# A change to a kernel

A Trainium2 kernel in raw Bass. Each change is traced through the code before it is run; then its result is given, and at the end why.

## The inputs

From the reference program:

~~~python
D_MODEL = 1024
BATCH = 1
SEQ = 512
DEPTH = 1
MEM_LEN = 256
FOX_HEADS = 8
FOX_HEAD_DIM = 64
DSA_HEADS = 8
DSA_HEAD_DIM = 64
IDX_HEADS = 8
IDX_DIM = 64
MEM_HEADS = 4
MEM_HEAD_DIM = 128
BRANCH_WIDTH = 512
N_BRANCHES = 3
D_FF = 2816
ROPE_THETA = 10000.0
Q_BLOCK = 128
TOPK_MAX = 256
EPS = 1e-6
SPLIT_SIZES = (
    BRANCH_WIDTH, BRANCH_WIDTH, BRANCH_WIDTH,
    FOX_HEADS,
    BRANCH_WIDTH, DSA_HEAD_DIM, DSA_HEAD_DIM,
    IDX_HEADS * IDX_DIM, IDX_DIM, IDX_HEADS,
    BRANCH_WIDTH,
    N_BRANCHES * D_MODEL,
)
SPLIT_POINTS = tuple(int(v) for v in np.cumsum(SPLIT_SIZES)[:-1])
D_IN = int(sum(SPLIT_SIZES))
HEAD_DIM = 64
N_HEADS_A = 8
N_KV_A = 2
N_HEADS_B = 8
N_KV_B = 2
WIDTH_A = N_HEADS_A * HEAD_DIM
WIDTH_B = N_HEADS_B * HEAD_DIM
MIX_WIDTH = WIDTH_A + WIDTH_B
WINDOW = 128
GRID_W = 64
D_FF_2 = ((8 * D_MODEL + 3 * 256 - 1) // (3 * 256)) * 256
IN_COLS = (N_HEADS_A + 2 * N_KV_A + N_HEADS_B + 2 * N_KV_B) * HEAD_DIM
def setup_inputs(seed=0):
    out = dict(first_inputs(seed))
    for name, value in second_inputs(seed + 1).items():
        if name != "x":
            out[name + "_2"] = value
    return out
def setup_inputs(seed=0):
    import zlib
    import numpy as np
    out = dict(_drawn_inputs(seed))
    spreads = {}
    factors = {'ffn1_norm': 3.6,
     'mix_norm': 3.261,
     'mem_norm': 8.0,
     'fox_q_norm': 8.0,
     'fox_k_norm': 8.0,
     'dsa_q_norm': 8.0,
     'dsa_k_norm': 8.0,
     'mem_q_norm': 8.0,
     'mem_k_norm': 8.0,
     'ffn2_norm': 5.041,
     'sink_b_2': 64.0,
     'norm_mix_pre_2': 7.77,
     'q_norm_a_2': 8.0,
     'k_norm_a_2': 8.0,
     'group_norm_a_2': 8.0,
     'group_norm_b_2': 8.0,
     'norm_mix_post_2': 8.0,
     'norm_ffn_pre_2': 8.0,
     'norm_ffn_post_2': 8.0}
    for name, (base, spread) in spreads.items():
        noise = np.random.default_rng([zlib.crc32(name.encode()), seed]).standard_normal(out[name].shape)
        drawn = base * np.exp(spread * noise) if base else spread * noise
        out[name] = __import__('jax').numpy.asarray(drawn.astype(out[name].dtype))
    for name, factor in factors.items():
        out[name] = (out[name] * factor).astype(out[name].dtype)
    return out
~~~

## The kernel

This version passes the check below. Parts that the changes do not touch are left out, as marked.

~~~python
from contextlib import ExitStack
import concourse.bass as bass
from concourse import mybir
ALU = mybir.AluOpType
ACT = mybir.ActivationFunctionType
AX = mybir.AxisListType
F32 = mybir.dt.float32
F32R = mybir.dt.float32r
I32 = mybir.dt.int32
P = 128
D = 1024
S = 512
# ... lines 13 to 15 left out
KC = D // P
# ... lines 17 to 33 left out
(G_F1, G_MIX, G_MEM, G_F2, G_PRE2, G_GN, G_POST2, G_FPRE2, G_FPOST2) = range(0, 72, 8)
G_FQ, G_FK, G_DQ, G_DK, G_MQ, G_MK, G_QA, G_KA, G_BF = range(72, 81)
N_GAIN = 82
C_ID, C_ONE, C_BLK, C_ROT, C_CAUSAL, C_UP, C_LOW, C_FREQ, C_SIGN = (
# ... lines 38 to 56 left out
def two_blocks(nc, t, out):
    ctx = ExitStack()
    with ctx:
# ... lines 60 to 67 left out
                n *= s
            return n
        def place(name, shape, dt=F32):
            a = top[0]
            top[0] += (size(shape) + 31) // 32 * 32
            return at(name, shape, a, dt)
        raw = place("raw", [P, RAW, D])
        w_hi = place("w_hi", [P, SPL, D], F32R)
        w_lo = place("w_lo", [P, SPL, D], F32R)
        hT = place("hT", [P, KC, S])
        const = place("const", [P, N_CONST + 2])
        ident_r = place("ident_r", [P, P], F32R)
        masks_r = place("masks_r", [P, 3, P], F32R)
        gain = place("gain", [P, N_GAIN + 2])
        cos1 = place("cos1", [P, S])
        sin1 = place("sin1", [P, S])
        iw_tok = place("iw_tok", [P, TT, HEADS])
        ones_r = place("ones_r", [P, P], F32R)
        zero_r = place("zero_r", [P, P], F32R)
        rowmax = place("rowmax", [P, 2, TT])
# ... lines 88 to 93 stand in the diff
        W = [work[:, i, :] for i in range(10)]
        shift = at("shift", [P, 2, S], work_at + 5 * 2048, F32R)
        den, sink_e, inverse, prob = W[3], W[2], W[4], W[7:10]
        ident = const[:, C_ID:C_ID + P]
        ones = const[:, C_ONE:C_ONE + P]
        blk64 = const[:, C_BLK:C_BLK + P]
        rot = const[:, C_ROT:C_ROT + P]
        base = top[0]
        u_at = base
        u_hi = at("u_hi", [P, KC, S], u_at, F32R)
        u_lo = at("u_lo", [P, KC, S], u_at + 16384, F32R)
        o_at = u_at + 32768
        x_at = o_at + 24576
        s_at = x_at + 24576
        assert s_at + 49152 <= nc.sbuf_usable_end, (s_at + 49152, nc.sbuf_usable_end)
        a_at = o_at
        x_tok = at("x_tok", [P, TT, D], a_at)
        gain_rows = at("gain_rows", [N_GAIN, P], a_at + 16384)
        pos_i = at("pos_i", [P, S], a_at + FT * 4096, I32)
        hid_hi = at("hid_hi", [P, FT, S], a_at, F32R)
# ... lines 114 to 189 left out
        mo = at("mo", [P, KC, S], a_at + 16384)
        out_tok = at("out_tok", [P, 2, D], a_at)
        c_dram = nc.dram_tensor("forget_sums", (2, HEADS, S), F32, kind="Internal").ap()
# ... lines 193 to 206 left out
        n_sq, n_acc, n_std, n_rec, n_t, n_hi, n_lo = (
# ... lines 208 to 233 left out
        def _(sp):
# ... lines 235 to 246 left out
            def panel(u, slot, w, a):
                unit(u, slot, raw_as(slot, KC), cols(w, a))
# ... lines 249 to 254 left out
            def ffn(u0, gate, up, down):
                def four(i):
                    for k in range(4):
                        panel(u0 + 4 * i + k, (u0 + k) % RAW, (gate, up)[k % 2], (2 * i + k // 2) * P)
# ... lines 259 to 281 left out
            with sp.Fori(0, 4) as i:
                for k, (w, a) in enumerate(((w_in, MQ), (kv, 0), (kv, BW), (w_in, IQ))):
                    panel(U_MEM + 4 * i + k, (U_MEM + k) % RAW, w, a + i * P)
            with sp.Fori(0, 4) as i:
                for k, a in enumerate((FQ, FK, FV, DQ)):
                    panel(U_FOX + 4 * i + k, (U_FOX + k) % RAW, w_in, a + i * P)
            with sp.Fori(0, 6) as i:
                for k in range(4):
                    panel(U_GATE + 4 * i + k, (U_GATE + k) % RAW, w_in, GT + (4 * i + k) * P)
            for mp in range(4):
                for place, n in enumerate(BRANCH_ORDER):
                    k = 3 * mp + place
                    slot = (U_BR + k) % RAW
                    unit(U_BR + k, slot, raw_as(slot, 4), cols(t["w_branch"][0, n], mp * 2 * P, 2 * P))
            def w_out(u0, w):
                with sp.Fori(0, 2) as i:
                    for k in range(4):
                        panel(u0 + 4 * i + k, (u0 + k) % RAW, w, (4 * i + k) * P)
# ... lines 300 to 302 left out
            for p in range(12):
                slot = (U_B2 + p) % RAW
                j, ab = p // 2 - 1, p % 2
                if j < 0 or j == 4:
                    panel(U_B2 + p, slot, w2, (KA, KB, VA, VB)[p % 2 + 2 * (j == 4)])
# ... lines 308 to 312 left out
                sp.wait_ge(split_ready, U_WO2 + m - RAW + 1)
                for ab in range(2):
                    for e in range(2):
                        rows = t["w_out_2"][0][512 * ab + 256 * e:512 * ab + 256 * (e + 1), m * P:(m + 1) * P]
                        sp.dma_start(raw_as(slot, KC)[HALVES[e], 4 * ab:4 * ab + 4, :],
                                     rows.rearrange("(j r) n -> r j n", r=HD)).then_inc(raw_loaded[slot], 16)
            ffn(U_GU3, t["w_gate_2"][0], t["w_up_2"][0], t["w_down_2"][0])
            for i in range(TT):
                sp.wait_ge(o_ready_a, i + 1)
                sp.wait_ge(o_ready_b, i + 1)
                sp.dma_start(out[0, i * P:(i + 1) * P, :], out_tok[:, i % 2, :]).then_inc(stored[i % 2], 16)
            for s in stored:
                sp.wait_ge(s, 16 * TT // 2)
        N_F1, N_MIX, N_MEM, N_F2, N_PRE, N_GRP, N_POST, N_FPRE, N_FPOST = range(9)
        SCALED = {N_MIX: 0, N_MEM: 1, N_GRP: 2, N_POST: 3, N_FPOST: 4}
        SPLITS = {N_F1: 0, N_MIX: 1, N_MEM: 2, N_F2: 3, N_PRE: 4, N_GRP: 5, N_FPRE: 6}
        H_PREP, H_MEM, H_FOX, H_DQ, H_B2 = 0, 1, 9, 17, 21
        R_PREP, R_IQ, R_DQ, R_B2 = 0, 2, 6, 10
        RR_PREP, RR_MEM, RR_FOX, RR_B2 = 0, 2, 6, 10
        S_MEM, S_FOX, S_IDX, S_DSA, S_B2 = 0, 12, 24, 29, 35
        VR_PREP, VR_MEM, VR_FOX, VR_B2 = 0, 1, 5, 9
        VT_MEM, VT_FOX, VT_DSA, VT_B2 = 0, 4, 8, 9
        A_MEM, A_FOX, A_DSA, A_B2 = (0, 0, 0, 0, 0), (16, 8, 8, 4, 4), (48, 40, 40, 12, 8), (80, 72, 72, 20, 12)
        def done_before(base, per, i):
            return tuple(a + b * i for a, b in zip(base, per))
        def causal(qt):
            return 0, qt + 1
        def window(qt):
            return max(0, qt - 1), min(TT, qt + 2)
        def whole(qt):
            return 0, TT
        def memory(qt):
            return 0, MT
        def q_blocks(keys, kb):
            q = [i for i in range(TT) if keys(i)[0] <= kb < keys(i)[1]]
            return q[0], q[-1] + 1
        def pair(st, keys, q=None, extra=None, extra_t=None, sinks=None):
            return [{"st": st, "keys": keys, "q": q or (st[f"q{e}h"], st[f"q{e}l"]), "k": (st[f"k{e}h"], st[f"k{e}l"]),
                     "rows": HALVES[e], "den": HALVES[1 - e], "v": slice(e * HD, e * HD + P), "e": e,
                     "extra": extra, "extra_t": extra_t,
                     "sink": sinks + 4 * e if sinks is not None else None} for e in range(2)]
        def group(heads):
            return 1 if heads[0]["den"] is None else 2
        def steps_of(heads):
            steps = []
            n = 0
# ... lines 359 to 413 left out
        SUM_BANK = 4
# ... lines 415 to 482 left out
        def _(pe):
# ... lines 484 to 495 left out
            def panel(u, slot, b, rhs, before=None):
                unit_mm(u, bank[b], rhs[0], rhs[1], per=(slot,), before=before)
            def amid(c0, *steps):
                def before(c):
                    if c == c0:
                        for step in steps:
                            step()
                return before
            U = (u_hi, u_lo)
            def sum_chunk(ni, c, b, n=S, per=KC):
                pe.wait_ge(n_sq, ni * KC + c + 1)
                pe.matmul(bank[b][:, 0:n], ones, W[c % 2][:, 0:n], start=(c % per == 0),
                          stop=(c % per == per - 1)).then_inc(n_acc, 1)
            def sum_total(ni, b):
                pe.wait_ge(n_acc, ni * KC + KC - 1)
                pe.matmul(bank[b][:], ones, W[3], start=True, stop=True).then_inc(n_acc, 1)
            def norm_sum(ni, n=S, groups=1):
                per = KC // groups
                for c in range(KC):
                    sum_chunk(ni, c, c // per, n, per)
            def norm_wait(ni):
                def before(c):
                    pe.wait_ge(n_lo, SPLITS[ni] * KC + c + 1)
                return before
            def ffn(fi, u0, ni):
                def two(it, first):
                    for k in range(2):
                        f = 2 * it + k
                        u = u0 + 4 * it + 2 * k
                        if not first:
# ... lines 526 to 532 stand in the diff
                        panel(u + 1, 1, 2 * k + 1, U)
                two(0, True)
                with pe.Fori(1, FT // 2) as it:
                    two(it, False)
                d0 = u0 + 2 * FT
                def down(j, slot, start, stop):
                    pe.wait_ge(split_ready, d0 + j + 1)
                    pe.wait_ge(f_lo, fi * FT + j + 1)
                    for m in (4, 5, 6, 7, 0, 1, 2, 3):
                        if start and m == 0:
                            pe.wait_ge(f_up, fi * FT + FT)
                        wh = w_hi[:, slot, m * P:(m + 1) * P]
                        wl = w_lo[:, slot, m * P:(m + 1) * P]
                        pe.matmul(bank[m][:], wh, hid_hi[:, j, :], start=start, stop=False)
                        pe.matmul(bank[m][:], wh, hid_lo[:, j, :], start=False, stop=False)
                        last = pe.matmul(bank[m][:], wl, hid_hi[:, j, :], start=False, stop=stop)
                    last.then_inc(unit_done, 1)
                down(0, 0, True, False)
                down(1, 1, False, False)
                with pe.Fori(1, FT // 2 - 1) as it:
# ... lines 553 to 582 left out
            def attend(done, heads, part="all", hooks={}):
                s0, t0, b0, h0 = done[:4]
                steps = steps_of(heads)
                def scores(h, qt):
# ... lines 587 to 595 left out
                    sums = [(job["q"][0][:, q], job["k"][0][:, k], 0, (hi - lo) * P)]
                    if job["extra"]:
                        sums += job["extra"](job["e"], qt, lo, hi)
                    for i, (lhs, rhs, c0, c1) in enumerate(sums):
                        last = pe.matmul(o[:, c0:c1], lhs, rhs, start=i == 0, stop=i == len(sums) - 1)
# ... lines 601 to 677 left out
            ffn(0, U_GU1, N_F1)
            norm_sum(N_MIX)
            for k in range(4):
                pe.wait_ge(n_std, N_MIX + 1)
                panel(U_PREP + k, k % SPL, k, U, norm_wait(N_MIX) if k == 0 else None)
# ... lines 683 to 701 left out
            def mem_head(i, second, first):
                u, h = U_MEM + 4 * i, H_MEM + 2 * i
                panel(u, 0, 2, U)
                def sum_q():
                    if second:
                        pe.wait_ge(h_std, h - 1)
                    head_sum(h, 6, W[0], ones)
                def km_hook(c):
                    if first:
                        norm_wait(N_MEM)(c)
# ... lines 712 to 714 left out
                def sum_k():
                    if second:
                        pe.wait_ge(h_std, h)
                    head_sum(h + 1, 7, W[2], ones, MEM)
                unit_mm(u + 2, bank[4], m_hi, m_lo, n=MEM, per=(0,), before=amid(6, sum_k))
# ... lines 720 to 725 left out
                panel(u + 3, 1, 5, U, amid(3, v))
# ... lines 727 to 737 left out
            def fox_pair(i, second):
# ... lines 739 to 742 left out
                panel(u, 0, 2, U)
# ... lines 744 to 747 left out
                panel(u + 1, 1, 3, U, amid(3, sum_q))
# ... lines 749 to 752 left out
                panel(u + 2, 0, 4, U, amid(3, sum_k))
# ... lines 754 to 759 left out
                panel(u + 3, 1, 5, U, amid(3, v))
# ... lines 761 to 768 left out
            def gates(i, first, hooks=(None,) * 4):
                for k in range(4):
                    if not first:
                        pe.wait_ge(g_sig, 4 * i + k - 3)
                    panel(U_GATE + 4 * i + k, k % SPL, 2 + k, U, hooks[k])
# ... lines 774 to 794 left out
            with pe.Fori(2, 6) as i:
                gates(i, False, (None, amid(3, lambda: head_sum(H_DQ + i - 2, 6, W[4], blk64)), None, None))
# ... lines 797 to 828 left out
            def w_out(u0, rhs, r0, before=None, later=None):
                for i in range(2):
                    for k in range(4):
# ... lines 832 to 834 left out
                        panel(u0 + m, k % SPL, k, rhs, before if m == 0 else later(m) if later else None)
# ... lines 836 to 838 left out
            ffn(1, U_GU2, N_F2)
            def mixer_in():
                u = U_B2
                def sum_a(j):
                    if j:
                        pe.wait_ge(h_std, H_B2 + j)
                    head_sum(H_B2 + j, 6, W[7 + 2 * (j % 2)], blk64)
                def turn_b(j):
                    pe.wait_ge(r_raw, RR_B2 + j + 1)
                    if j:
                        pe.wait_ge(r_out, R_B2 + 2 * j - 1)
                    rotate(0, raw_b[:, j % 2, :])
                def turn_a(j):
                    pe.wait_ge(h_out, H_B2 + j + 1)
                    if j:
                        pe.wait_ge(r_out, R_B2 + 2 * j)
                    rotate(7, raw_a[:, j % 3, :])
                def first_key(c):
                    if c == 0:
                        pe.wait_ge(f_out, KC + 3)
                    norm_wait(N_PRE)(c)
                panel(u, 0, 2, U, first_key)
                panel(u + 1, 1, 3, U)
# ... lines 862 to 868 stand in the diff
                    j = p // 2 - 1
                    at_c = {}
                    if p == 4:
                        at_c = {2: lambda: turn_a(0), 4: lambda: sum_a(1), 5: lambda: turn_b(1)}
                    elif p % 2 == 0:
                        at_c = {2: lambda: turn_b(j), 4: lambda: sum_a(j)}
                    else:
                        at_c = {6: lambda: turn_a(j)}
                    if p == 11:
                        at_c[5] = lambda: (pe.wait_ge(r_out, R_B2 + 9), attend(A_B2, b2_heads, part="first"))
                        at_c[7] = lambda: (pe.wait_ge(h_std, H_B2 + 5), values(VR_B2, 6, W[0]))
                    return lambda c: at_c[c]() if c in at_c else None
                for p in range(4, 12):
                    j = (p - 4) // 2
                    if p % 2 == 0:
                        pe.wait_ge(qa_raw, j + 1)
                    else:
                        pe.wait_ge(r_raw, RR_B2 + j + 1)
                    panel(u + p, p % SPL, 2 + p % 4, U, hooks(p))
                attend(A_B2, b2_heads, part="rest", hooks={
# ... lines 889 to 891 left out
            norm_sum(N_GRP, groups=2)
            pe.wait_ge(n_std, N_GRP + 2)
            w_out(U_WO2, U, 8, norm_wait(N_GRP), lambda m: amid(4, lambda: sum_chunk(N_POST, m - 1, SUM_BANK)))
            sum_chunk(N_POST, KC - 1, SUM_BANK)
            pe.wait_ge(n_std, N_POST + 2)
            ffn(2, U_GU3, N_FPRE)
            norm_sum(N_FPOST)
            pe.wait_ge(n_std, N_FPOST + 2)
            pe.wait_ge(x_ready, 3 * KC)
            for i in range(TT):
                if i >= 2:
                    pe.wait_ge(o_ready_a, i - 1)
                    pe.wait_ge(o_ready_b, i - 1)
                for half in range(2):
                    for c in range(4):
                        last = pe.transpose(bank[2 * (i % 2) + half][:, c * P:(c + 1) * P],
                                            hT[:, 4 * half + c, i * P:(i + 1) * P], ident)
                    last.then_inc(ot_done, 1)
        @block.scalar
# ... lines 911 to 922 stand in the diff
                    act.activation(W[2 + g][:, 0:n], bank[b + g][:, 0:n], ACT.Sqrt, scale=groups / D, bias=EPS).then_inc(n_std, 1)
            def norm_hi(ni, dst, n=S):
# ... lines 925 to 938 stand in the diff
                    act.wait_ge(f_gate, fi * FT + f + 1)
                    if not first:
                        act.wait_ge(f_prod, fi * FT + f - 1)
                    act.activation(W[6 + k], W[k], ACT.Silu).then_inc(f_silu, 1)
                def high(f, k):
                    act.wait_ge(f_prod, fi * FT + f + 1)
                    act.activation(hid_hi[:, f, :], W[8 + k], ACT.Copy).then_inc(f_hi, 1)
                def two(it, first):
                    for k in range(2):
                        f = 2 * it + k
                        silu(f, k, first)
                        high(f, k)
                two(0, True)
                with act.Fori(1, FT // 2) as it:
                    two(it, False)
            def head_square(i, u, b, sq, rw, n=S):
                act.wait_ge(unit_done, u + 1)
                act.activation(sq[:, 0:n], bank[b][:, 0:n], ACT.Square).then_inc(h_sq, 1)
                copy(rw[:, 0:n], bank[b][:, 0:n], h_raw)
            def head_std(i, b, sq, width, n=S):
                act.wait_ge(h_sum, i + 1)
                act.activation(sq[:, 0:n], bank[b][:, 0:n], ACT.Sqrt, scale=1.0 / width, bias=EPS).then_inc(h_std, 1)
# ... lines 961 to 966 left out
            def attend(done, heads, put, hooks={}):
                s0, t0, b0, h0, g0 = done
# ... lines 969 to 987 left out
                def output(h):
# ... lines 989 to 992 left out
                    if h % size == 0 and not (isinstance(g0, int) and g0 + h == 0):
                        act.wait_ge(a_rec, g0 + h // size)
# ... lines 995 to 1016 left out
            act.dma_start(x_tok[:], t["x"][0].rearrange("(i p) d -> p i d", p=P)).then_inc(ld_x, 16)
            act.dma_start(const[:, 0:N_CONST], t["const"]).then_inc(ld_const, 16)
            act.wait_ge(gain_zero, 1)
            for row, name in ((G_F1, "ffn1_norm"), (G_MIX, "mix_norm"), (G_MEM, "mem_norm"), (G_F2, "ffn2_norm"),
                              (G_PRE2, "norm_mix_pre_2"), (G_POST2, "norm_mix_post_2"),
                              (G_FPRE2, "norm_ffn_pre_2"), (G_FPOST2, "norm_ffn_post_2")):
                act.dma_start(gain_rows[row:row + KC, :], t[name][0].rearrange("(c p) -> c p", p=P)).then_inc(ld_gain, 16)
            for k, name in enumerate(("group_norm_a_2", "group_norm_b_2")):
                for e in range(2):
                    act.dma_start(gain_rows[G_GN + 4 * k:G_GN + 4 * k + 4, HALVES[e]],
                                  t[name][0, 256 * e:256 * (e + 1)].rearrange("(c p) -> c p", p=HD)).then_inc(ld_gain, 16)
            for row, name in ((G_FQ, "fox_q_norm"), (G_FK, "fox_k_norm"), (G_DQ, "dsa_q_norm"), (G_DK, "dsa_k_norm"),
                              (G_QA, "q_norm_a_2"), (G_KA, "k_norm_a_2")):
                for h in range(2):
                    act.dma_start(gain_rows[row:row + 1, h * HD:(h + 1) * HD], t[name]).then_inc(ld_gain, 16)
            act.dma_start(gain_rows[G_MQ:G_MQ + 1, :], t["mem_q_norm"]).then_inc(ld_gain, 16)
            act.dma_start(gain_rows[G_MK:G_MK + 1, :], t["mem_k_norm"]).then_inc(ld_gain, 16)
            act.dma_start(gain_rows[G_BF:G_BF + 1, 0:HEADS], t["b_forget"]).then_inc(ld_gain, 16)
            act.dma_start(pos_i[:], t["positions"].to_broadcast([P, S])).then_inc(ld_pos, 16)
            act.dma_start(sink[:], t["sink_b_2"].to_broadcast([P, HEADS])).then_inc(ld_sink, 16)
# ... lines 1037 to 1043 stand in the diff
            act.activation(cos1[:], W[1], ACT.Sin).then_inc(trig_a, 1)
            def f_here(fi):
                return lambda c: act.wait_ge(f_out, fi * KC + c + 1)
            squares(N_MIX, hT, f_here(0))
            act.dma_start(m_tok[:], t["mem"][0].rearrange("(i p) d -> p i d", p=P)).then_inc(ld_mem, 16)
            norm_std(N_MIX)
            norm_hi(N_MIX, u_hi)
            act.wait_ge(n_lo, (N_MIX + 1) * KC)
            act.wait_ge(unit_done, U_PREP + 1)
            copy(W[7][0:HD], bank[0][0:HD, :], r_raw)
            raw_copy(U_PREP + 1, 1, W[2])
            head_square(H_PREP, U_PREP + 2, 2, W[0], W[1])
            value_copy(U_PREP + 3, 3, dvT[:])
            head_std(H_PREP, 4, W[0], HD)
            act.wait_ge(iw_t, 1)
            act.activation(iw_tok[:], bank[5][:, 0:TT * HD].rearrange("p (i n) -> p i n", i=TT)[:, :, 32:32 + HEADS],
                           ACT.Copy, scale=float(HEADS ** -0.5 * HD ** -0.5)).then_inc(iw_ready, 1)
            act.wait_ge(fg, 3)
            act.activation(W[9][0:HEADS], W[9][0:HEADS], ACT.Exp).then_inc(fg_a, 1)
            act.wait_ge(fg_a, 1)
# ... lines 1064 to 1118 left out
            with act.Fori(0, 2) as i:
                for k, st in enumerate((fst, fst2)):
                    for e in range(2):
                        r = HALVES[1 - e].start
                        sums = c_dram[:, bass.ds(4 * i + 2 * k + e, 1), :].rearrange("a b n -> a (b n)")
                        act.dma_start(st[f"q{e}h"][r:r + 2, :].bitcast(F32), sums).then_inc(ld_c, 16)
                        act.dma_start(st[f"k{e}h"][r + 2:r + 4, :].bitcast(F32), sums).then_inc(ld_c, 16)
# ... lines 1126 to 1145 left out
            with act.Fori(2, 6) as i:
                act.wait_ge(h_out, H_DQ + i - 2)
                act.activation(W[4], dq[:, bass.ds(i - 2, 1), :].rearrange("p a n -> p (a n)"), ACT.Square).then_inc(h_sq, 1)
# ... lines 1149 to 1168 left out
            gained_hi(N_F2, G_F2, lambda c: act.wait_ge(res, c + 1))
            ffn(1)
            gained_hi(N_PRE, G_PRE2, f_here(1), b=5)
            act.dma_start(tab2[:], t["rope2"]).then_inc(ld_tab, 16)
            def mixer_in():
                def square_a(j):
# ... lines 1175 to 1177 left out
                    act.activation(W[7 + 2 * (j % 2)], raw_a[:, j % 3, :], ACT.Square).then_inc(h_sq, 1)
# ... lines 1179 to 1216 left out
            squares(N_POST, mo, lambda c: act.wait_ge(res, KC + c + 1))
            norm_std(N_POST, b=SUM_BANK)
            gained_hi(N_FPRE, G_FPRE2, lambda c: act.wait_ge(x_ready, KC + c + 1))
# ... lines 1220 to 1228 left out
        def _(dve):
            def norm_recip(std_no, n=S, groups=1):
                for g in range(groups):
                    dve.wait_ge(n_std, std_no + g + 1)
                    dve.reciprocal(W[2 + g][:, 0:n], W[2 + g][:, 0:n]).then_inc(n_rec, 1)
            def norm_split(ni, std_no, src, g0, hi, lo, n=S, groups=1):
                norm_recip(std_no, n, groups)
                per = KC // groups
                def low(c):
                    dve.wait_ge(n_hi, SPLITS[ni] * KC + c + 1)
                    dve.tensor_tensor(lo[:, c, :], W[4 + c % 2][:, 0:n], hi[:, c, :].bitcast(F32),
                                      ALU.subtract).then_inc(n_lo, 1)
                dve.wait_ge(n_rec, std_no + groups)
                for c in range(KC):
                    if c >= 2:
                        dve.wait_ge(n_lo, SPLITS[ni] * KC + c - 1)
                    dve.scalar_tensor_tensor(out=W[4 + c % 2][:, 0:n], in0=src[:, c, :], scalar=gain[:, g0 + c:g0 + c + 1],
                                             in1=W[2 + c // per][:, 0:n], op0=ALU.mult, op1=ALU.mult).then_inc(n_t, 1)
                    if c:
                        low(c - 1)
                low(KC - 1)
            def gained_low(ni, g0, c):
# ... lines 1251 to 1264 stand in the diff
                    for k in range(2):
                        f = 2 * it + k
                        u = u0 + 4 * it + 2 * k
                        if not first:
                            dve.wait_ge(f_lo, fi * FT + f - 1)
                        dve.wait_ge(unit_done, u + 1)
                        dve.tensor_tensor(W[k], bank[2 * k][:], W[2], ALU.mult).then_inc(f_gate, 1)
                        dve.wait_ge(unit_done, u + 2)
                        dve.tensor_tensor(W[4 + k], bank[2 * k + 1][:], W[2], ALU.mult).then_inc(f_up, 1)
                        dve.wait_ge(f_up, fi * FT + f + 1)
                        dve.wait_ge(f_silu, fi * FT + f + 1)
                        dve.tensor_tensor(W[8 + k], W[6 + k], W[4 + k], ALU.mult).then_inc(f_prod, 1)
                        dve.wait_ge(f_hi, fi * FT + f + 1)
                        dve.tensor_tensor(hid_lo[:, f, :], W[8 + k], hid_hi[:, f, :].bitcast(F32),
                                          ALU.subtract).then_inc(f_lo, 1)
                two(0, True)
                with dve.Fori(1, FT // 2) as it:
                    two(it, False)
                if between:
# ... lines 1284 to 1290 left out
            def half_residual(m):
                dve.scalar_tensor_tensor(out=hT[:, m, :], in0=bank[m][:], scalar=0.5, in1=hT[:, m, :],
                                         op0=ALU.mult, op1=ALU.add).then_inc(f_out, 1)
# ... lines 1294 to 1299 left out
            def rope(j, src, b, cos, sin, tmp, dst_):
# ... lines 1301 to 1309 left out
                dve.tensor_tensor(dst_, dst_, tmp, ALU.add).then_inc(r_out, 1)
# ... lines 1311 to 1313 left out
            def attend(done, heads, put, part="all", hooks={}, lows=True):
                s0, t0, b0, h0, g0 = done
# ... lines 1316 to 1345 left out
                def output(g):
                    last = (g + 1) * group(heads) - 1
                    dve.wait_ge(a_o, h0 + last + 1)
                    if last in sunk:
                        k = sunk.index(last) // 2 + 1
                        dve.wait_ge(a_e, t0 + max(x[3] for x in steps if x[0] == last) + 1)
                        dve.tensor_tensor(den, den, sink_e, ALU.add).then_inc(a_den, 1)
                        dve.wait_ge(a_den, k)
                    if g:
                        dve.wait_ge(a_out, g0 + g)
                    dve.reciprocal(inverse, den).then_inc(a_rec, 1)
                    dve.wait_ge(a_rec, g0 + g + 1)
# ... lines 1358 to 1403 left out
            def norm_add(ni, std_no, src, g0, x0, also=None):
                norm_recip(std_no)
                dve.wait_ge(n_rec, std_no + 1)
                def add(c):
                    dve.wait_ge(n_t, SCALED[ni] * KC + c + 1)
                    dve.tensor_tensor(hT[:, c, :], hT[:, c, :], W[4 + c % 2], ALU.add).then_inc(x_ready, 1)
                for c in range(KC):
                    if c >= 2:
                        dve.wait_ge(x_ready, x0 + c - 1)
                    dve.scalar_tensor_tensor(out=W[4 + c % 2], in0=src[:, c, :], scalar=gain[:, g0 + c:g0 + c + 1],
                                             in1=W[2], op0=ALU.mult, op1=ALU.mult).then_inc(n_t, 1)
                    if c:
                        add(c - 1)
                    if c >= 2 and also:
                        also(c - 2)
                add(KC - 1)
                if also:
                    also(KC - 2)
                    also(KC - 1)
            dve.memset(gain_rows[:], 0.0).then_inc(gain_zero, 1)
            for c in range(KC):
                dve.wait_ge(xt_done, c + 1)
                dve.tensor_copy(hT[:, c, :], bank[c][:]).then_inc(x_ready, 1)
            dve.wait_ge(gain_t, 1)
            dve.tensor_copy(gain[:, 0:N_GAIN], bank[1][:, 0:N_GAIN]).then_inc(const_r, 1)
            dve.wait_ge(const_r, 1)
            for g, scale in ((G_FQ, HD ** -0.5), (G_DQ, HD ** -0.5), (G_QA, HD ** -0.5), (G_MQ, P ** -0.5)):
                last = dve.tensor_scalar(gain[:, g:g + 1], bank[1][:, g:g + 1], float(scale), None, ALU.mult)
            last.then_inc(gain_ready, 1)
# ... lines 1433 to 1438 stand in the diff
            dve.memset(zero_r[:].bitcast(F32), 0.0)
            dve.tensor_copy(masks_r[:], const[:, C_CAUSAL:C_CAUSAL + 3 * P].rearrange("p (m n) -> p m n", m=3))
            def angles():
                step = [0]
                def link(ins):
                    step[0] += 1
                    ins.then_inc(trig, 1)
                    dve.wait_ge(trig, step[0])
                ROUND = 12582912.0
                PI = 3.1415925
                TWO_PI = (6.28125, 0.0019350051879882812, 3.0199159819567e-07)
                a, n, m = W[3], W[4], W[5]
                dve.wait_ge(ld_pos, 16)
                link(dve.tensor_copy(a, pos_i[:]))
                link(dve.tensor_scalar(a, a, const[:, C_FREQ:C_FREQ + 1], None, ALU.mult))
                link(dve.tensor_scalar(n, a, 1.0 / 6.283185307179586, ROUND, ALU.mult, ALU.add))
                link(dve.tensor_scalar(n, n, ROUND, None, ALU.subtract))
                link(dve.tensor_scalar(m, a, 1.0 / 6.283185307179586, 0.25, ALU.mult, ALU.add))
                link(dve.tensor_scalar(m, m, ROUND, None, ALU.add))
                link(dve.tensor_scalar(m, m, ROUND, None, ALU.subtract))
                for dst_, turns, quarter in ((W[0], n, 0.0), (W[1], m, 1.5707963267948966)):
                    src = a
                    for part in TWO_PI:
                        link(dve.scalar_tensor_tensor(out=dst_, in0=turns, scalar=-part, in1=src,
                                                      op0=ALU.mult, op1=ALU.add))
                        src = dst_
                    link(dve.tensor_scalar(dst_, dst_, quarter, PI, ALU.add, ALU.min))
# ... lines 1466 to 1469 left out
            ffn(0, U_GU1, N_F1, N_F1, half_residual, angles)
            norm_split(N_MIX, N_MIX, hT, G_MIX, u_hi, u_lo)
# ... lines 1472 to 1474 left out
            dve.tensor_scalar(z, W[7][0:HEADS], gain[0:HEADS, G_BF:G_BF + 1], None, ALU.add).then_inc(fg, 1)
# ... lines 1476 to 1484 left out
            dve.tensor_tensor_scan(e, W[6][0:HEADS], z, 0.0, ALU.mult, ALU.add).then_inc(fg, 1)
# ... lines 1486 to 1529 left out
            def index_pair(i, first):
                for k in range(6):
# ... lines 1532 to 1537 left out
                    else:
                        dve.wait_ge(ix_acc, 6 * i + k - 2)
                        dve.scalar_tensor_tensor(out=sc, in0=W[k % 3][:, 0:n], scalar=weight, in1=sc,
                                                 op0=ALU.mult, op1=ALU.add).then_inc(ix_acc, 1)
# ... lines 1542 to 1545 left out
            for qt in range(1, TT):
                d = score[:, qt, qt * P:(qt + 1) * P]
                dve.tensor_tensor(d, d, const[:, C_CAUSAL:C_CAUSAL + P], ALU.add).then_inc(tk_rep, 1)
# ... lines 1549 to 1580 left out
            for place, n in enumerate(BRANCH_ORDER):
                c = slice(4 * n, 4 * n + 4)
                dve.wait_ge(o_split_hi, place + 1)
                dve.tensor_tensor(o_lo[:, c, :], oT[:, c, :], o_hi[:, c, :].bitcast(F32), ALU.subtract).then_inc(o_split, 1)
            def mixed(mp, first):
                if not first:
                    dve.wait_ge(b_lo, 2 * mp)
                for place, n in enumerate(BRANCH_ORDER):
                    dve.wait_ge(unit_done, U_BR + 3 * mp + place + 1)
                    for half in range(2):
                        dve.tensor_tensor(W[3 * half + n], bank[2 * n + half][:], sig[:, KC * n + 2 * mp + half, :],
                                          ALU.mult).then_inc(b_mul, 1)
                for half in range(2):
                    dve.wait_ge(b_mul, 6 * mp + 5 + half)
                    dve.tensor_tensor(W[3 * half], W[3 * half], W[3 * half + 1], ALU.add).then_inc(b_add, 1)
                for half in range(2):
                    dve.wait_ge(b_add, 4 * mp + 1 + half)
                    dve.tensor_tensor(W[3 * half], W[3 * half], W[3 * half + 2], ALU.add).then_inc(b_add, 1)
                for half in range(2):
                    dve.wait_ge(b_hi, 2 * mp + half + 1)
                    dve.tensor_tensor(mix_lo[:, 2 * mp + half, :], W[3 * half], mix_hi[:, 2 * mp + half, :].bitcast(F32),
                                      ALU.subtract).then_inc(b_lo, 1)
            mixed(0, True)
            with dve.Fori(1, 4) as mp:
                mixed(mp, False)
# ... lines 1606 to 1628 stand in the diff
                    dve.wait_ge(unit_done, U_B2 + 2 * j + 1)
                    if j >= 3:
                        dve.wait_ge(s_lo, S_B2 + 2 * (j - 3) + 2)
                    dve.tensor_tensor(raw_a[:, j % 3, :], bank[2 + 2 * (j % 2)][:], r_all, ALU.mult).then_inc(qa_raw, 1)
                def raw_v_of(e):
                    dve.wait_ge(unit_done, U_B2 + 10 + e + 1)
                    dve.tensor_tensor(W[e], bank[4 + e][:], r_all, ALU.mult).then_inc(v_raw, 1)
                def norm_a(j):
                    head_norm(H_B2 + j, W[7 + 2 * (j % 2)], raw_a[:, j % 3, :], G_KA if j == 0 else G_QA)
                def turn_a(j):
                    x = raw_a[:, j % 3, :]
                    rope(R_B2 + 2 * j + 1, x, 7, tab2[:, 0, :], tab2[:, 1, :], turn_tmp[:], x)
                def turn_b(j):
                    x = raw_b[:, j % 2, :]
                    rope(R_B2 + 2 * j, x, 0, tab2[:, 2, :], tab2[:, 3, :], turn_tmp[:], x)
                def low_a(j):
                    s = S_B2 + (LAST_A if j == 4 else 2 * j + 1)
                    if j == 0:
                        halves_low(s, (ast["k0l"], ast["k1l"]), raw_a[:, 0, :], (ast["k0h"], ast["k1h"]))
                    else:
# ... lines 1649 to 1667 left out
                turn_b(0)
# ... lines 1669 to 1671 left out
                for j in range(1, 5):
                    norm_a(j)
                    if j < 4:
                        raw_a_of(j + 1)
                    else:
                        raw_v_of(0)
                    turn_b(j)
                    low_a(j - 1)
                    dve.wait_ge(h_out, H_B2 + j + 1)
                    if j < 4:
                        turn_a(j)
                        low_b(j)
                def put(r, g):
                    return o2T[r, (g % 2) * 4 + g // 2, :]
                attend(A_B2, b2_heads, put, part="first")
                attend(A_B2, b2_heads, put, part="rest", lows=False, hooks={
                    0: lambda: value_low(S_B2 + V_A, ast, 6), 1: lambda: raw_v_of(1), 2: lambda: turn_a(4),
                    3: lambda: (low_b(4), low_a(4)), 5: lambda: value_low(S_B2 + V_B, bst, 5)})
            mixer_in()
            norm_split(N_GRP, N_GRP, o2T, G_GN, u_hi, u_lo, groups=2)
# ... lines 1692 to 1698 stand in the diff
            norm_add(N_FPOST, N_FPOST + 1, fT, G_FPOST2, 2 * KC)
            for i in range(TT):
                dve.wait_ge(ot_done, 2 * i + 1)
                if i >= 2:
                    dve.wait_ge(stored[i % 2], 16 * (i // 2))
                dve.tensor_copy(out_tok[:, i % 2, 0:512], bank[2 * (i % 2)][:]).then_inc(o_ready_a, 1)
def constants():
    import numpy as np
    c = np.zeros((P, N_CONST), np.float32)
    i = np.arange(P)
    c[:, C_ID:C_ID + P] = np.eye(P)
    c[:, C_ONE:C_ONE + P] = 1.0
    c[:, C_BLK:C_BLK + P] = i[:, None] // HD == i[None, :] // HD
    c[i, C_ROT + (i ^ 32)] = 1.0
    c[:, C_CAUSAL:C_CAUSAL + P] = np.where(i[None, :] > i[:, None], NEG, 0.0)
    c[:, C_UP:C_UP + P] = np.where(i[None, :] > i[:, None], NEG, 0.0)
    c[:, C_LOW:C_LOW + P] = np.where(i[None, :] < i[:, None], NEG, 0.0)
    pairs = np.arange(0, HD, 2, dtype=np.float32) / np.float32(HD)
    freq = np.power(np.float32(10000.0), -pairs).astype(np.float32)
# ... lines 1718 to 1751 left out
~~~

## The check

Each version is built for the chip and then run in the instruction-level simulator with its race detector on. The run must end, and the outputs must be finite and agree with the reference within bounds. A version can fail by a data race, a semaphore race, a deadlock, NaN or inf, wrong values, a read of memory that it has not written, or a refusal by the build. The simulator fills memory that was never written with NaN and refuses most reads of bytes that still belong to an earlier tile.

## Change 1, to the kernel above

~~~diff
--- before.py
+++ after.py
@@ -88,6 +88,7 @@
         negmax = place("negmax", [P, 2, TT])
         sink = place("sink", [P, HEADS])
         best8 = place("best8", [P, TT, 8])
+        root_one = place("root_one", [P, 8])
         top[0] = (top[0] + 63) // 64 * 64
         work_at = top[0]
         work = place("work", [P, 10, S])
@@ -526,7 +527,7 @@
                             pe.wait_ge(f_gate, fi * FT + f - 1)
                         hook = None
                         if first:
-                            hook = amid(2, lambda: sum_total(ni, SUM_BANK)) if k else norm_wait(ni)
+                            hook = amid(7 if ni == N_F1 else 1, lambda: sum_total(ni, SUM_BANK)) if k else norm_wait(ni)
                         panel(u, 0, 2 * k, U, hook)
                         if not first:
                             pe.wait_ge(f_up, fi * FT + f - 1)
@@ -862,7 +863,7 @@
                 def sums():
                     pe.wait_ge(f_out, KC + 6)
                     sum_total(N_PRE, 5)
-                panel(u + 2, 0, 4, U, amid(2, sums, lambda: turn_b(0)))
+                panel(u + 2, 0, 4, U, lambda c: sums() if c == 0 else turn_b(0) if c == 3 else None)
                 pe.wait_ge(n_std, N_PRE + 1)
                 panel(u + 3, 1, 5, U, amid(1, lambda: sum_a(0)))
                 def hooks(p):
@@ -911,12 +912,15 @@
         def _(act):
             def copy(out_, in_, s, **kw):
                 act.activation(out_, in_, ACT.Copy, **kw).then_inc(s, 1)
+            def load_root():
+                act.activation(root_one[:, 0:1], ones[:, 0:1], ACT.Sqrt)
             def squares(ni, src, ready, n=S):
                 for c in range(KC):
                     ready(c)
                     if ni * KC + c >= 2:
                         act.wait_ge(n_acc, ni * KC + c - 1)
                     act.activation(W[c % 2][:, 0:n], src[:, c, :], ACT.Square).then_inc(n_sq, 1)
+                load_root()
             def norm_std(ni, n=S, groups=1, b=0):
                 act.wait_ge(n_acc, ni * KC + KC)
                 for g in range(groups):
@@ -925,14 +929,20 @@
                 for c in range(KC):
                     act.wait_ge(n_t, SCALED[ni] * KC + c + 1)
                     act.activation(dst[:, c, :], W[4 + c % 2][:, 0:n], ACT.Copy).then_inc(n_hi, 1)
-            def gained_hi(ni, g0, ready, b=SUM_BANK):
+            def gained_hi(ni, g0, ready, b=SUM_BANK, eager=True):
+                def square(c):
+                    if c >= 2:
+                        act.wait_ge(n_acc, ni * KC + max(1, c - 2))
+                    act.activation(W[c % 2], hT[:, c, :], ACT.Square).then_inc(n_sq, 1)
                 for c in range(KC):
                     ready(c)
                     act.activation(u_hi[:, c, :], hT[:, c, :], ACT.Identity, scale=gain[:, g0 + c:g0 + c + 1]).then_inc(n_hi, 1)
-                for c in range(KC):
-                    if c >= 2:
-                        act.wait_ge(n_acc, ni * KC + max(1, c - 2))
-                    act.activation(W[c % 2], hT[:, c, :], ACT.Square).then_inc(n_sq, 1)
+                    if eager:
+                        square(c)
+                if not eager:
+                    for c in range(KC):
+                        square(c)
+                load_root()
                 norm_std(ni, b=b)
             def ffn(fi):
                 def silu(f, k, first):
@@ -1037,7 +1047,7 @@
             def x_here(c):
                 act.wait_ge(x_ready, c + 1)
             act.wait_ge(gain_ready, 1)
-            gained_hi(N_F1, G_F1, x_here)
+            gained_hi(N_F1, G_F1, x_here, eager=False)
             ffn(0)
             act.wait_ge(trig, N_ANGLE)
             act.activation(sin1[:], W[0], ACT.Sin).then_inc(trig_a, 1)
@@ -1251,14 +1261,14 @@
                 dve.wait_ge(n_hi, SPLITS[ni] * KC + c + 1)
                 dve.scalar_tensor_tensor(out=u_lo[:, c, :], in0=hT[:, c, :], scalar=gain[:, g0 + c:g0 + c + 1],
                                          in1=u_hi[:, c, :].bitcast(F32), op0=ALU.mult, op1=ALU.subtract).then_inc(n_lo, 1)
-            def add_squares(ni):
-                for c in range(1, KC):
-                    dve.wait_ge(n_sq, ni * KC + c + 1)
-                    if c > 1:
-                        dve.wait_ge(n_acc, ni * KC + c - 1)
-                    dve.tensor_tensor(W[3], W[0] if c == 1 else W[3], W[c % 2], ALU.add).then_inc(n_acc, 1)
+            def add_square(ni, c):
+                if c == 0:
+                    return
+                dve.wait_ge(n_sq, ni * KC + c + 1)
+                if c > 1:
+                    dve.wait_ge(n_acc, ni * KC + c - 1)
+                dve.tensor_tensor(W[3], W[0] if c == 1 else W[3], W[c % 2], ALU.add).then_inc(n_acc, 1)
             def ffn(fi, u0, ni, std_no, finish, between=None):
-                add_squares(ni)
                 norm_recip(std_no)
                 dve.wait_ge(n_rec, std_no + 1)
                 def two(it, first):
@@ -1433,6 +1443,8 @@
             dve.wait_ge(gain_ready, 1)
             for c in range(KC):
                 gained_low(N_F1, G_F1, c)
+            for c in range(KC):
+                add_square(N_F1, c)
             dve.wait_ge(ld_const, 16)
             dve.tensor_copy(ident_r[:], ident)
             dve.tensor_copy(ones_r[:], ones)
@@ -1606,23 +1618,27 @@
             for m in range(KC):
                 dve.wait_ge(unit_done, U_WO + m + 1)
                 dve.tensor_tensor(hT[:, m, :], bank[m % 4][:], hT[:, m, :], ALU.add).then_inc(res, 1)
+                if m:
+                    add_square(N_F2, m - 1)
                 if 1 <= m <= 4:
                     gained_low(N_F2, G_F2, m - 1)
             for c in range(4, KC):
                 gained_low(N_F2, G_F2, c)
+            add_square(N_F2, KC - 1)
             def residual_and_low(m):
                 half_residual(m)
                 if m:
                     gained_low(N_PRE, G_PRE2, m - 1)
             ffn(1, U_GU2, N_F2, N_F2, residual_and_low)
             gained_low(N_PRE, G_PRE2, KC - 1)
+            for c in range(KC):
+                add_square(N_PRE, c)
             value_ones(ast)
             value_ones(bst)
             empty_halves(ast, ("kh", "kl"))
             empty_halves(bst, ("kh", "kl"))
             def mixer_in():
                 r_all = W[2]
-                add_squares(N_PRE)
                 norm_recip(N_PRE)
                 dve.wait_ge(n_rec, N_PRE + 1)
                 def raw_a_of(j):
@@ -1692,7 +1708,7 @@
             for m in range(KC):
                 dve.wait_ge(unit_done, U_WO2 + m + 1)
                 dve.tensor_copy(mo[:, m, :], bank[m % 4][:]).then_inc(res, 1)
-            norm_add(N_POST, N_POST + 1, mo, G_POST2, KC, lambda c: gained_low(N_FPRE, G_FPRE2, c))
+            norm_add(N_POST, N_POST + 1, mo, G_POST2, KC, lambda c: (gained_low(N_FPRE, G_FPRE2, c), add_square(N_FPRE, c)))
             def to_fT(m):
                 dve.tensor_copy(fT[:, m, :], bank[m][:]).then_inc(f_out, 1)
             ffn(2, U_GU3, N_FPRE, N_FPRE + 1, to_fT)
~~~

### Trace

1. Hunks in order.
   - H1: new SBUF tile `root_one` [P, 8], 32 bytes per partition, ahead of `work`.
   - H2: PE `ffn` moves `sum_total(ni, SUM_BANK)` in panel k=1 from chunk 2 to chunk 7 (N_F1) or 1 (other norms); bank 4, W[3], `n_acc`.
   - H3: PE `mixer_in` moves `sums` to chunk 0 and `turn_b(0)` to chunk 3 of panel u+2; bank 5 and bank 0.
   - H4: ACT `load_root`, a Sqrt of `ones[:, 0:1]` into `root_one`, appended to `squares`.
   - H5: ACT `gained_hi` gets `eager=True`, putting each Square right after the same chunk's `u_hi` write; `load_root` before `norm_std`.
   - H6: the N_F1 call passes `eager=False`.
   - H7: DVE `add_squares` becomes `add_square(ni, c)` and leaves `ffn`.
   - H8: DVE N_F1 adds run after the N_F1 `gained_low` loop.
   - H9: DVE N_F2 adds go inside the residual loop; the N_PRE adds come after `ffn(1, ...)` and the last `gained_low`; `add_squares(N_PRE)` leaves `mixer_in`.
   - H10: N_FPRE adds go into the `also` callback of `norm_add`.

2. H1. Growth is at most 64 bytes after the rounding of `top[0]`. RAW, SPL and N_CONST stand in lines left out, so the total cannot be formed and the sum is skipped.

3. H4. Who writes `ones` before the first Sqrt? `act.dma_start(const[:, 0:N_CONST], t["const"])` does. ACT itself waits for `gain_ready`, which DVE raises after `gain_t`. The PE work before that is left out here; the transposes it must make need `ident`, which lies in the same `const` tile. DVE's `dve.wait_ge(ld_const, 16)` comes later, so that line does not close it; the deciding PE lines are unseen. Operands are SBUF to SBUF on ScalarE, which is legal. `root_one` is written repeatedly by one engine and read by nobody; between two of these writes ACT waits for work of DVE that itself follows a wait for the `n_std` raised after the first of them.

4. H2, H6 and H8, norm N_F1 (ni=0). ACT makes all eight `u_hi` chunks first, so `n_hi` reaches 8 with no wait on `n_acc`. DVE's eight `gained_low` calls wait for `n_hi` 1..8 and pass. Then add_square(0,1) waits for `n_sq` 2, gives `n_acc` 1; Square(2) waits for `n_acc` 1; Square(3) for max(1,1)=1; Square(7) for 5. The seventh add gives 7, and PE's `pe.wait_ge(n_acc, ni * KC + KC - 1)` is 7. The chain advances, and `eager=False` is what allows DVE to delay its adds here.

5. Is W[c % 2] safe in the eager order? Square(c) overwrites what add c-2 read; add number j is the j-th increment, so waiting for c-2 is the right count. For c=2, W[0] is read by add 1, and the wait is 1. That closes by `max(1, c - 2)`.

6. H9, N_F2 (ni=3, base 24). ACT: `res` 1, u_hi(0), Square(0); `res` 2, u_hi(1), Square(1); `res` 3, u_hi(2), Square(2) after `n_acc` 25. DVE: m=0 residual; m=1 residual, add_square(0) returns, gained_low(0); m=2 residual, add_square(1) waits for `n_sq` 26, which needs only `res` 2, and gives `n_acc` 25; gained_low(1). At m=5, add_square(4) waits for `n_sq` 29 and `n_acc` 27; Square(4) needs `n_acc` 26 from add 2, done at m=3. After the loop gained_low(4..7) and add 7 follow: Square(7) needs 29, from add 5 at m=6. The adds keep up with the squares, so no cycle arises.

7. H10, N_FPRE. `also(c - 2)` does gained_low(c-2), then add_square(c-2), after `add(c - 1)` has raised `x_ready`. ACT's Square(2) needs add 1, issued in `also(1)`; that needs u_hi(1) and Square(1), which need no add. In `also(3)`, gained_low(3) needs u_hi(3), which stands behind Square(2); its add 1 came two calls earlier. For c=7, Square(6) needs add 4, done. The order holds.

8. H9, N_PRE (ni=4, base 32). Which mode does ACT use? The line `gained_hi(N_PRE, G_PRE2, f_here(1), b=5)` is not edited, so `eager` is True. Earlier norms gave `n_acc` 8 each: 0..3 make 32. ACT by hand:
   - c=0: `f_out` 9, u_hi(0), `n_hi` 33, Square(0).
   - c=1: `f_out` 10, u_hi(1), `n_hi` 34, Square(1).
   - c=2: `f_out` 11, u_hi(2), `n_hi` 35, then `act.wait_ge(n_acc, ni * KC + max(1, c - 2))`, that is 33.
   - c=3: u_hi(3), `n_hi` 36, is behind that wait on the same engine.

9. Who can raise `n_acc` to 33? Only add_square(N_PRE, 1), in the loop `for c in range(KC): add_square(N_PRE, c)`, which stands after `ffn(1, U_GU2, N_F2, N_F2, residual_and_low)` and after `gained_low(N_PRE, G_PRE2, KC - 1)`. PE's only N_PRE increment, `sum_total(N_PRE, 5)`, itself waits for `n_acc` 39.

10. Does DVE get that far? `residual_and_low(m)` runs gained_low(m-1) for m ≥ 1. gained_low(N_PRE, c) waits for `n_hi` ≥ `SPLITS[ni] * KC + c + 1` with SPLITS[N_PRE] = 4. For c=0,1,2 it needs 33, 34, 35, all given. For c=3, at m=4, it needs 36. ACT gives 36 only past its wait for `n_acc` 33, and DVE gives 33 only past this wait. The finish loop lies in left-out lines, but its order does not matter: gained_low(KC - 1), needing `n_hi` 40, is printed in front of the adds in any case. ACT and DVE hold each other for ever.

11. H3, briefly. PE's `sums` waits for `f_out` KC+6 and `n_acc` 39. It lies downstream: DVE stops at m=4, `f_out` reaches 13 at most, and norm_wait(N_PRE) holds PE earlier in panel u. Bank 5 is not written by panels u or u+1, which use banks 2 and 3, so the move itself shows no new bank overlap.

12. Weighing. The cycle in N_PRE is certain on every schedule, since it follows from in-order waits on two engines. The unseen `ld_const` ordering in step 3 is only an open point and has no printed fault. The forecast is a hang in the second FFN's tail: ACT waiting for `n_acc` 33, DVE waiting for `n_hi` 36.

Verdict before the run: it deadlocks (chance of passing: 3 in 100).

### Result

The version deadlocked.

~~~text
DeadlockException: Deadlock detected!
simulate(): machine quiescent with 63 timeline(s) still parked — deadlock:
  core 0 I-10454: parked on SemWait { wait: SyncWait { sync_type: semaphore, id: 133, ant_name: Some("n_hi"), wait_mode: sem_ge_imm, wait_value: Some(36), wait_reg: None }, receive_overhead_ns: 7 }
  core 0 I-1105: parked on SemWait { wait: SyncWait { sync_type: semaphore, id: 109, ant_name: Some("unit_done"), wait_mode: sem_ge_imm, wait_value: Some(213), wait_reg: None }, receive_overhead_ns: 35 }
[cut]
~~~

## Trying a fix

Steps 8 to 10 found this fault: the message's wait for `n_hi` 36 is the one step 10 derives for `gained_low(N_PRE, G_PRE2, 3)`. The list is cut before any `n_acc` wait. The N_PRE adds must alternate with the low parts, which keeps the eager squares.

~~~diff
--- before.py
+++ after.py
@@ -1630,8 +1630,8 @@
                 if m:
                     gained_low(N_PRE, G_PRE2, m - 1)
+                    add_square(N_PRE, m - 1)
             ffn(1, U_GU2, N_F2, N_F2, residual_and_low)
             gained_low(N_PRE, G_PRE2, KC - 1)
-            for c in range(KC):
-                add_square(N_PRE, c)
+            add_square(N_PRE, KC - 1)
             value_ones(ast)
             value_ones(bst)
~~~

At m=2 the first add needs only Square(1) and raises `n_acc` to 33, so Square(2) and the fourth `u_hi` can follow before m=4 asks for `n_hi` 36. Seven adds still give 39. W[3] is free, because `ffn(1, ...)` waited for `n_std` after its last sum. The risk lies in what the hang hid: the moved `sums` and `turn_b(0)`, the N_FPRE callback, and the later writes of `root_one`. Their printed counts hold, so a pass is likely. Chance of passing: 85 in 100.

The patched version passed the check.

The run confirms that alternating the adds with the low parts removes the deadlock, in the simulator and not on a chip. The patch cures the fault. `eager=True` stays for N_PRE; what goes is the separate block of N_PRE adds on DVE after `ffn(1, ...)`. The forecast's "At m=2" rests on the left-out finish loop calling m in rising order, which is likely. The two edits in the hunk were run together, neither alone. The "must alternate" above is too strong: by the code, `eager=False` in the N_PRE call would also break the cycle, since all eight `u_hi` writes would then precede the first `n_acc` wait, but it gives up the eager squares; that was not run.

## Why change 1 failed

The code decides the case: each wait can be met only by an instruction queued behind the other. Before the change all eight `u_hi` writes preceded the squares, so DVE's low parts needed no add. The Trainium skill calls ScalarE and VectorE queues strict FIFO (PSUM page) and lists unsatisfiable waits as a cause of hangs, so a chip would hang too; not run.

The trace in hindsight. The forecast of a hang was right, and steps 8 to 10 decided it.

Step 10's "at m=4" assumes the order of the finish loop, whose lines are left out; the step covers this with the printed `gained_low(N_PRE, G_PRE2, KC - 1)`, which stands before the adds whatever that order.

Step 3 left `ld_const` against `load_root` open on unseen PE lines. The patched version keeps `load_root` and passed, so the check finds no fault there. The orders in steps 4, 6 and 7, and the moved calls of step 11, also stand in the patched version.

To carry over. When a producer's loop is fused so that a reuse wait falls between its outputs, check that the increment meeting that wait does not come after the consumer's wait for a later output. Run the check for every caller, because here only N_PRE added all its squares last while using the eager order.
